# A change to a kernel

A Trainium2 kernel in raw Bass. Each change is traced through the code before it is run; then its result is given, and at the end why.

## The inputs

From the reference program:

~~~python
D_MODEL = 2048
BATCH = 1
SEQ = 256
DEPTH = 1
CHUNK = 64
EPS = 1e-6
M_HEADS = 8
M_HEAD_DIM = D_MODEL // M_HEADS
M_WIDTH = M_HEADS * M_HEAD_DIM
M_CONV = 4
A_HEADS = 8
A_QK_DIM = D_MODEL // (2 * A_HEADS * 2) * 2
A_V_DIM = 2 * A_QK_DIM
A_QK_WIDTH = A_HEADS * 2 * A_QK_DIM
A_WIDTH = A_HEADS * A_V_DIM
Q_BLOCK = 128
ALIBI_SLOPES = 2.0 ** (-8.0 * np.arange(1, A_HEADS + 1) / A_HEADS)
D_FF = 5632
FF_CONV = 3
IN_SIZES = (2 * M_WIDTH,
            M_WIDTH,
            M_WIDTH,
            2 * M_HEADS,
            A_QK_WIDTH,
            A_QK_WIDTH,
            A_WIDTH,
            2 * D_MODEL)
IN_TOTAL = int(sum(IN_SIZES))
IN_SPLITS = [int(s) for s in np.cumsum(IN_SIZES)[:-1]]
kernel_name = 'hybrid_mlstm_diffattn_convffn'
_drawn_inputs = setup_inputs
def setup_inputs(seed: int = 0) -> dict:
    key = jax.random.key(seed)
    ks = jax.random.split(key, 24)
    f32 = jnp.float32
    def nrm(k, shape, scale):
        return jax.random.normal(k, shape, f32) * scale
    def gain(k, n):
        return 1.0 + nrm(k, (DEPTH, n), 0.02)
    b_i = nrm(ks[3], (DEPTH, M_HEADS), 0.1)
    b_f = jnp.linspace(3.0, 6.0, M_HEADS, dtype=f32)[None, :] + nrm(ks[4], (DEPTH, M_HEADS), 0.1)
    return {
        'x': nrm(ks[0], (BATCH, SEQ, D_MODEL), 1.0),
        'g_pre_mix': gain(ks[1], D_MODEL),
        'w_in': nrm(ks[2], (DEPTH, D_MODEL, IN_TOTAL), D_MODEL ** -0.5),
        'b_gates': jnp.concatenate([b_i, b_f], axis=-1),
        'm_conv_w': nrm(ks[5], (DEPTH, M_CONV, 2 * M_WIDTH), M_CONV ** -0.5),
        'm_conv_b': nrm(ks[6], (DEPTH, 2 * M_WIDTH), 0.02),
        'm_head_norm': gain(ks[7], M_WIDTH),
        'lambda_q1': nrm(ks[8], (DEPTH, A_QK_DIM), 0.1),
        'lambda_k1': nrm(ks[9], (DEPTH, A_QK_DIM), 0.1),
        'lambda_q2': nrm(ks[10], (DEPTH, A_QK_DIM), 0.1),
        'lambda_k2': nrm(ks[11], (DEPTH, A_QK_DIM), 0.1),
        'a_head_norm': gain(ks[12], A_WIDTH),
        'w_branch_m': nrm(ks[13], (DEPTH, M_WIDTH, D_MODEL), M_WIDTH ** -0.5),
        'w_branch_a': nrm(ks[14], (DEPTH, A_WIDTH, D_MODEL), A_WIDTH ** -0.5),
        'w_out': nrm(ks[15], (DEPTH, D_MODEL, D_MODEL), D_MODEL ** -0.5),
        'g_post_mix': gain(ks[16], D_MODEL),
        'g_pre_ffn': gain(ks[17], D_MODEL),
        'w_up': nrm(ks[18], (DEPTH, D_MODEL, 2 * D_FF), D_MODEL ** -0.5),
        'ffn_conv_w': nrm(ks[19], (DEPTH, FF_CONV, 2 * D_FF), FF_CONV ** -0.5),
        'ffn_conv_b': nrm(ks[20], (DEPTH, 2 * D_FF), 0.02),
        'w_down': nrm(ks[21], (DEPTH, D_FF, D_MODEL), D_FF ** -0.5),
        'g_post_ffn': gain(ks[22], D_MODEL),
    }
def setup_inputs(seed=0):
    import zlib
    import numpy as np
    out = dict(_drawn_inputs(seed))
    spreads = {}
    factors = {'m_conv_b': 8.0,
     'm_head_norm': 6.09,
     'a_head_norm': 4.23,
     'g_post_mix': 3.504,
     'g_pre_ffn': 3.415,
     'ffn_conv_b': 3.428,
     'g_post_ffn': 4.887}
    for name, (base, spread) in spreads.items():
        noise = np.random.default_rng([zlib.crc32(name.encode()), seed]).standard_normal(out[name].shape)
        drawn = base * np.exp(spread * noise) if base else spread * noise
        out[name] = __import__('jax').numpy.asarray(drawn.astype(out[name].dtype))
    for name, factor in factors.items():
        out[name] = (out[name] * factor).astype(out[name].dtype)
    return out
~~~

## The kernel

This version passes the check below. Parts that the changes do not touch are left out, as marked.

~~~python
from contextlib import ExitStack
import numpy as np
import concourse.bass as bass
from concourse import mybir
F32 = mybir.dt.float32
F32R = mybir.dt.float32r
ALU = mybir.AluOpType
ACT = mybir.ActivationFunctionType
AX_X = mybir.AxisListType.X
ds = bass.ds
P = 128
T = 256
TB = T // P
D = 2048
KT = D // P
HEADS = 8
HD = D // HEADS
QKD = 128
DFF = 5632
# ... lines 20 to 29 left out
RING = 4
UNIT = 1024
PITCH = UNIT + 32
LOOKAHEAD = 3
UNITS_CHUNK = KT // 2
TURNS_MIX, U_MIX = 4, 8 * UNITS_CHUNK
TURNS_BR, U_BR = 4, 3 * UNITS_CHUNK
TURNS_OUT, U_OUT = KT // 4, 8
TURNS_UP, U_UP = DFF // 512, 2 * UNITS_CHUNK
TURNS_DOWN, U_DOWN = FT // 4, 8
BASE_MIX = 0
BASE_BR = BASE_MIX + TURNS_MIX * U_MIX
BASE_OUT = BASE_BR + TURNS_BR * U_BR
BASE_UP = BASE_OUT + TURNS_OUT * U_OUT
BASE_DOWN = BASE_UP + TURNS_UP * U_UP
UNITS = BASE_DOWN + TURNS_DOWN * U_DOWN
def away(u):
    return u % RING * PITCH
# ... lines 48 to 51 left out
def home_mix(u):
    return level_h(u) if u % U_MIX // UNITS_CHUNK in (2, 5) else away(u)
C_GPM, C_GMH, C_GAH, C_GPF = 0, 16, 32, 48
C_GB = 64
# ... lines 56 to 62 stand in the diff
PIECES = ((0, 0, HALF), (0, HALF, HALF), (1, 0, HALF), (1, HALF, HALF // 2), (1, HALF + HALF // 2, HALF // 2))
PIECES_EARLY = (0, 1, 3)
ROW_PIECES = ((0, 0, HALF), (0, HALF, HALF)) + tuple((1, c, HALF // 2) for c in range(0, D, HALF // 2))
QUARTER = D // 4
PIECES_OF = [[i for i, p in enumerate(PIECES) if p[0] == b] for b in range(TB)]
ROW_PIECES_OF = [[i for i, p in enumerate(ROW_PIECES) if p[0] == b] for b in range(TB)]
S_ID, S_ALIBI, S_TRI, S_SLOPE, S_ALL = 0, 128, 512, 640, 648
# ... lines 70 to 81 left out
def channel_rows(a):
# ... lines 83 to 85 left out
    rows = [a[n].reshape(-1, P) for n in ("g_pre_mix", "m_head_norm", "a_head_norm", "g_pre_ffn")]
# ... lines 87 to 89 left out
def build_layer(nc, x, w_in, w_branch_m, w_branch_a, w_out, g_post_mix, w_up, w_down, g_post_ffn,
# ... lines 91 to 97 left out
    with ctx:
        def sb(name, shape, dt=F32, stack=ctx):
            return stack.enter_context(nc.sbuf_tensor(name, shape, dt))
        def sem(name):
            return ctx.enter_context(nc.semaphore(name))
        raw = sb("raw", [P, RING, UNIT])
        w_hi = sb("w_hi", [P, RING * PITCH], F32R)
        w_lo = sb("w_lo", [P, RING * PITCH], F32R)
        sb("h_shift", [P, 16])
        h = sb("h", [P, 2 * KT * T + 16], F32R)
        h_hi, h_lo = (h[:, i * KT * T:(i + 1) * KT * T].rearrange("p (k t) -> p k t", t=T) for i in range(2))
        chan = sb("chan", [P, C_ALL])
        shp = sb("shp", [P, S_ALL])
        stat = sb("stat", [P, 16])
        terms = sb("terms", [P, 3, 4])
        ident = shp[:, S_ID:S_ID + P]
        mix = ExitStack()
        gm = sb("gm", [P, KT, T], stack=mix)
        hm_hi = sb("hm_hi", [P, KT, T], F32R, stack=mix)
# ... lines 117 to 145 left out
        x1 = sb("x1", [P, TB, D])
# ... lines 147 to 149 left out
        xn = sb("xn", [P, TB, D])
        gate = xn[:, 0, :].rearrange("p (t c) -> p t c", c=T)
        poly = xn[:, 1, :].rearrange("p (t c) -> p t c", c=T)
        ps = ctx.enter_context(nc.psum_tensor("ps", [P, 8, 512], F32))
        raw_loaded = [sem(f"raw_loaded{i}") for i in range(RING)]
        raw_free = sem("raw_free")
        hi_done = sem("hi_done")
        lo_done = raw_free
        pe_done = sem("pe_done")
        x_loaded = [sem(f"x_loaded{i}") for i in range(len(ROW_PIECES))]
# ... lines 160 to 165 left out
        x_ms = sem("x_ms")
        x_sum = sem("x_sum")
        x_rs = sem("x_rs")
# ... lines 169 to 174 stand in the diff
        gates_psum = sem("gates_psum")
        gates_lo = sem("gates_lo")
        gates_sb = sem("gates_sb")
# ... lines 178 to 227 left out
        gained = sem("gained")
# ... lines 229 to 237 left out
        val_read = sem("val_read")
        act_ready = sem("act_ready")
        fin_ready = sem("fin_ready")
        stored = sem("stored")
        block = ctx.enter_context(nc.Block())
        def tile_bank(k):
            return (2, 3, 4, 5, 6, 2, 3, 4)[k // 2]
        gate_a = og[:].rearrange("p t c -> p (t c)")[0:HEADS, :]
        gate_g = neg_g[:].rearrange("p h t -> p (h t)")[0:HEADS, :]
        iT = gate_a[:, 768:1024]
        gate_log, fT = gate_g[:, 768:1024], gate_g[:, 1024:1280]
        f_lo = neg_g[:].rearrange("p h t -> p (h t)")[F_ROW:F_ROW + HEADS, 1280:1536]
# ... lines 250 to 255 stand in the diff
            b, c0, n = PIECES[i]
            return tensor[:, b, c0:c0 + n]
        def row_piece(tensor, i):
            b, c0, n = ROW_PIECES[i]
            return tensor[:, b, c0:c0 + n]
        def ps_piece(i):
            b, c0, n = PIECES[i]
            return ps[:, 4 * b + c0 // 512:4 * b + (c0 + n) // 512, :].rearrange("p b c -> p (b c)")
        def rows_place(u, by_halves):
            return (u % 4, u // 4) if by_halves else (u // 2, u % 2)
        def last_split(u):
            if u < RING:
                return w_hi[:, level_ks(u):level_ks(u) + UNIT], w_lo[:, level_ks(u):level_ks(u) + UNIT]
            return h_units[0][:, u % RING, :], h_units[1][:, u % RING, :]
        def next_tile(u, first, last):
            if first:
                return {5: 4, 6: 5, 7: 6}.get(u)
            if last:
# ... lines 274 to 278 left out
        def _(sp):
            def load(n, slot, dst_src):
                sp.wait_ge(raw_free, n + 1)
                dst, src = dst_src
                sp.dma_start(dst, src).then_inc(raw_loaded[slot], 16)
# ... lines 284 to 302 left out
            for i in range(len(ROW_PIECES)):
                sp.dma_start(row_piece(gm_rows, i), row_piece(x_v, i)).then_inc(x_loaded[i], 16)
            sp.dma_start(v[:, 0, 0, 0:KT * 2 * HEADS], chan_rows[:, C_ALL:C_ALL + KT * 2 * HEADS]).then_inc(wif_loaded, 16)
# ... lines 306 to 321 left out
            for i in range(len(ROW_PIECES)):
                sp.wait_ge(fin_ready, i + 1)
                sp.dma_start(row_piece(out_v, i), row_piece(xn, i)).then_inc(stored, 16)
            sp.wait_ge(stored, 16 * len(ROW_PIECES))
        @block.gpsimd
        def _(pool):
# ... lines 328 to 332 left out
            def root(out_ap, in_ap, eps):
                n = out_ap.shape[1]
                nc.gpsimd.tensor_tensor(out_ap, in_ap, terms[:, eps, 0:n], ALU.add)
                pool.drain()
# ... lines 337 to 341 left out
            nc.gpsimd.memset(hm_hi[:, :, 0:P].bitcast(F32), 0.0).then_inc(wif_zero, 1)
# ... lines 343 to 347 left out
            def inverse_root(b, column, ready, count, out_column, done):
                pool.wait_ge(ready, count)
                nc.gpsimd.tensor_tensor(stat[:, out_column + b:out_column + b + 1], stat[:, column:column + 1],
                                        terms[:, 0, 0:1], ALU.pow).then_inc(done, 1)
# ... lines 352 to 356 left out
            src, dst = a0, a1
            for k in (1, 2, 4, 8, 16, 32, 64, 128):
                then(nc.gpsimd.tensor_tensor(dst[:, PADS:], src[:, PADS:], src[:, PADS - k:384 - k], ALU.add))
                src, dst = dst, src
# ... lines 361 to 363 left out
            src, dst = g0, g1
            for k in (1, 2, 4, 8, 16, 32, 64, 128):
# ... lines 366 to 368 left out
                src, dst = dst, src
# ... lines 370 to 382 left out
            with pool.Fori(0, TURNS_MIX) as g:
# ... lines 384 to 389 left out
                pool.drain()
                nc.gpsimd.tensor_tensor(ss[:, 8:12], ss[:, 8:12], den, ALU.add)
                pool.drain()
                root(ss[:, 12:16], ss[:, 8:12], 2).then_inc(m_rs, 1)
            for b in range(TB):
                inverse_root(b, S_MS + PIECES_OF[b][0], mix_sum, b + 1, S_RS, mix_rs)
                inverse_root(b, X_MS + ROW_PIECES_OF[b][0], x_sum, TB + b + 1, X_RS, x_rs)
            for b in range(TB):
                inverse_root(b, S_MS + PIECES_OF[b][0], mix_sum, TB + b + 1, S_RS, mix_rs)
        @block.scalar
        def _(scalar):
            def copy(out_ap, in_ap, scale=1.0):
                return nc.scalar.activation(out_ap, in_ap, ACT.Copy, scale=scale)
            def split(n4, n, slot, at):
                scalar.wait_ge(raw_loaded[slot], n4 * 16 + 16)
                scalar.wait_ge(pe_done, n + 1)
                copy(w_hi[:, at:at + UNIT], raw[:, slot, :]).then_inc(hi_done, 1)
            def split_ahead(turn, per_turn, base, u, home):
                u += LOOKAHEAD
# ... lines 409 to 424 stand in the diff
                                     accum_out=stat[:, column + i:column + i + 1]).then_inc(done, 1)
            nc.scalar.sem_inc(read_act, 2)
            nc.scalar.sem_inc(ga_read, 1)
            scalar.dma_start(shp[:, 0:S_ALIBI], consts[:, 0:S_ALIBI]).then_inc(ident_loaded, 16)
            scalar.dma_start(chan[:, 0:C_EARLY], chan_rows[:, 0:C_EARLY]).then_inc(chan_loaded, 16)
            for i in range(len(ROW_PIECES)):
                scalar.wait_ge(x_loaded[i], 16)
                squares(row_piece(gm_rows, i), i, ROW_PIECES[i], ha_hi[:].rearrange("p t c -> p (t c)"), X_MS, x_ms)
            scalar.wait_ge(wif_loaded, 16)
            scalar.wait_ge(wif_zero, 1)
# ... lines 435 to 443 stand in the diff
            scalar.dma_start(lams[:, 0:4 * QKD], lambdas.partition_broadcast(P)).then_inc(lam_loaded, 16)
            def gate_rows():
                scalar.wait_ge(gates_psum, 1)
                for part, row in ((iT, LO_ROW), (f_lo, LO_ROW + F_ROW)):
                    ins = nc.scalar.activation(part, ps[row:row + HEADS, 7, 0:T], ACT.Identity,
                                               bias=chan[row:row + HEADS, C_GB:C_GB + 1])
                ins.then_inc(gates_lo, 1)
            def gate_exponents():
                scalar.wait_ge(gates_sb, 1)
                nc.scalar.activation(gate_log, fT, ACT.Abs)
                scalar.drain()
# ... lines 455 to 457 left out
                scalar.drain()
# ... lines 459 to 461 left out
            def conv_terms(g, c, pair, dst, tiles):
                for t in tiles:
                    tile = g * 4 + (t + (KT if c == 4 else 0))
                    nc_in = ps[:, 2 * pair + t // 2, t % 2 * T:t % 2 * T + T]
                    ins = nc.scalar.activation(dst[:, t, :], nc_in, ACT.Identity, bias=chan[:, ds(tile + C_MCB, 1)],
                                               scale=chan[:, ds(tile + (C_MCW + 96), 1)])
# ... lines 468 to 477 stand in the diff
                        copy(qT[:], banks(0, 2, T)).then_inc(read_act, 1)
                    if u == 15:
                        scalar.wait_ge(pe_done, g * U_MIX + units_done(u))
                        copy(kT[:], banks(2, 2, T)).then_inc(read_act, 1)
                    if u == 23:
                        scalar.wait_ge(pe_done, g * U_MIX + units_done(u))
                        copy(v[:, :, :, 0:HD], ps[:, 0:2, :].rearrange("p b (j c) -> p b j c", j=2)).then_inc(read_act, 1)
# ... lines 485 to 493 left out
                    if u == 25:
                        scalar.wait_ge(a_probT, g + 1)
                        copy(attnT[:], ps[:, 4:6, 0:384]).then_inc(a_probT_sb, 1)
# ... lines 497 to 510 left out
                    if u in (31, 32, 39, 40):
# ... lines 512 to 514 left out
                        if t0 == 0:
                            scalar.wait_ge(pe_done, g * U_MIX + units_done(u))
# ... lines 517 to 529 left out
                    if u == 47:
                        scalar.wait_ge(pe_done, g * U_MIX + units_done(u))
                        copy(v[:, :, :, 0:HD], ps[:, 2:4, :].rearrange("p b (j c) -> p b j c", j=2)).then_inc(read_act, 1)
# ... lines 533 to 541 left out
                    if u == 55:
                        scalar.wait_ge(pe_done, g * U_MIX + units_done(u))
# ... lines 544 to 551 left out
                    if u == 63:
                        scalar.wait_ge(pe_done, g * U_MIX + units_done(u))
# ... lines 554 to 557 left out
            with scalar.Fori(0, TURNS_BR) as g:
                for u in range(U_BR):
                    split_ahead(g, U_BR, BASE_BR, u, away)
                    if u == 7:
                        scalar.wait_ge(pe_done, g * U_BR + units_done(BASE_BR + u))
                        scalar.wait_ge(y_ready, g + 1)
                        nc.scalar.activation(ga[:], banks(4, 2, T), ACT.Tanh, scale=0.5).then_inc(ga_read, 1)
            def split_last(first_unit, u):
                n = first_unit + u
                scalar.wait_ge(raw_loaded[u % RING], n // RING * 16 + 16)
                if u < RING:
                    scalar.wait_ge(pe_done, n + 1)
                copy(last_split(u)[0], raw[:, u % RING, :]).then_inc(hi_done, 1)
            def rows_phase(turns, per_turn, base, src, scale, src_ready, then_load, rest=None):
                for k in range(RING):
                    copy(ks_hi[:, k:k + 1, :], src[:, k:k + 1, :], scale=scale).then_inc(ks_h, 1)
                if rest:
                    rest()
                def turn(g, first, last):
                    for u in range(per_turn):
# ... lines 578 to 585 left out
                        if k:
                            copy(ks_hi[:, k % RING:k % RING + 1, :], src[:, ds(g * 4 + k, 1), :], scale=scale).then_inc(ks_h, 1)
# ... lines 588 to 591 left out
            def load_residual():
                scalar.dma_start(x1[:], x_v).then_inc(xres_loaded, 16)
# ... lines 594 to 597 left out
            def output_squares(i, phase):
                if i in PIECES_EARLY:
                    scalar.wait_ge(piece_done, phase * len(PIECES_EARLY) + PIECES_EARLY.index(i) + 1)
                else:
                    last = (BASE_UP, UNITS)[phase] - 1
                    scalar.wait_ge(pe_done, units_done(last if i == len(PIECES) - 1 else last - RING))
                squares(ps_piece(i), i, PIECES[i], act_flat, S_MS, ms_piece)
            def residual_squares(i):
                scalar.wait_ge(x1_ready, i + 1)
                squares(row_piece(x1, i), i, ROW_PIECES[i], act_flat[:, TB * D:], X_MS, x_ms)
            def first_up_split(u):
                scalar.wait_ge(raw_loaded[u], BASE_UP // RING * 16 + 16)
                copy(w_hi[:, away(u):away(u) + UNIT], raw[:, u, :]).then_inc(hi_done, 1)
# ... lines 611 to 615 left out
            first_up_split(0)
            first_up_split(1)
            output_squares(3, 0)
            output_squares(4, 0)
# ... lines 620 to 626 stand in the diff
                    ins = nc.scalar.activation(dst[:, t, :], ps[:, 2 * pair + t // 2, t % 2 * T:t % 2 * T + T], ACT.Identity,
                                               bias=chan[:, ds(tile + C_FCB, 1)], scale=chan[:, ds(tile + (C_FCW + 176), 1)])
                    if t % 2:
                        ins.then_inc(up_bias, 1)
            def value_terms(g):
                scalar.wait_ge(pe_done, g * U_UP + units_done(BASE_UP + U_UP - 1))
                up_terms(g, FT, 1, gate[:, 4:8, :])
            def up_turn(g, first):
                for u in range(U_UP):
                    if u or not first:
                        split_ahead(g, U_UP, BASE_UP, u, away)
                    if u == 0 and not first:
                        value_terms(g - 1)
                    if u == 7:
                        scalar.wait_ge(pe_done, g * U_UP + units_done(BASE_UP + u))
# ... lines 642 to 660 left out
        def _(vec):
            def stt(out_ap, in0, scalar, in1, op0, op1):
                return nc.vector.scalar_tensor_tensor(out=out_ap, in0=in0, scalar=scalar, in1=in1, op0=op0, op1=op1)
            def split(n, slot, at):
                vec.wait_ge(hi_done, n + 1)
                nc.vector.tensor_tensor(w_lo[:, at:at + UNIT], raw[:, slot, :],
                                        w_hi[:, at:at + UNIT].bitcast(F32), ALU.subtract).then_inc(lo_done, 1)
            def split_ahead(turn, per_turn, base, u, home):
                u += LOOKAHEAD
                split(turn * per_turn + (base + u), u % RING, home(u))
            def norm_tiles(count, gain, between):
# ... lines 672 to 693 stand in the diff
                    nc.vector.tensor_scalar(quarter_of(dst, b, q), quarter_of(src, b, q), stat[:, X_RS + b:X_RS + b + 1], None,
                                            ALU.mult).then_inc(xn_ready, 1)
            mean_square(ROW_PIECES_OF[0], X_MS, x_ms, 0, x_sum)
            normed(0, gm_rows, gm_rows, 0)
            mean_square(ROW_PIECES_OF[1], X_MS, x_ms, 0, x_sum)
            vec.wait_ge(wif_h, 1)
            for col, c0 in ((0, 0), (F_ROW, HEADS)):
# ... lines 701 to 711 stand in the diff
                nc.vector.tensor_tensor(fT, ps[F_ROW:F_ROW + HEADS, 7, 0:T], f_lo, ALU.add).then_inc(gates_sb, 1)
            lams = on[:].rearrange("p a b c -> p (a b c)")
            def lambda_dots():
                nc.vector.tensor_scalar(chan[:, C_GMH:C_GMH + KT], chan[:, C_GMH:C_GMH + KT], 0.5, None, ALU.mult)
                nc.vector.tensor_scalar(chan[:, C_GAH:C_GAH + KT], chan[:, C_GAH:C_GAH + KT], 1.0 - LAM_INIT, None,
# ... lines 717 to 719 left out
                vec.drain()
                nc.vector.reduce_sum(lam[:, 0:2], lams[:, 512:768].rearrange("p (a c) -> p a c", a=2), AX_X).then_inc(lam_dots, 1)
            def lambda_full():
                vec.wait_ge(lam_exp, 1)
                stt(lam[:, 2:3], lam[:, 1:2], -LAM_INIT, lam[:, 0:1], ALU.add, ALU.subtract)
# ... lines 725 to 729 left out
            def conv_taps(g, c, pair, dst, tiles, taps, first_tile, weight, stride):
                for j in range(1, taps):
                    for t in tiles:
                        tile = g * 4 + (first_tile + t)
                        off = t % 2 * T
                        ins = stt(dst[:, t, j:], ps[:, 2 * pair + t // 2, off:off + T - j],
                                  chan[:, ds(tile + (weight + (taps - 1 - j) * stride), 1)], dst[:, t, j:], ALU.mult, ALU.add)
                    if j < taps - 1:
                        vec.drain()
# ... lines 739 to 750 stand in the diff
                        vec.wait_ge(a_score, g * 2 + (j + 1))
                        stt(prob[:, 2 * j:2 * j + 2, :], alibi, shp[:, ds(g * 2 + (S_SLOPE + j), 1)],
                            ps[:, 4 + 2 * j:6 + 2 * j, 0:384], ALU.mult, ALU.add)
                        vec.drain()
                        nc.vector.reduce_max(mx[:, j, 0, :], prob[:, 2 * j:2 * j + 2, 0:128], AX_X)
                        nc.vector.reduce_max(mx[:, j, 1, :], prob[:, 2 * j:2 * j + 2, 128:384], AX_X)
                        vec.drain()
                        nc.vector.tensor_scalar(mx[:, j, :, :], mx[:, j, :, :], -SCALE_A, None, ALU.mult).then_inc(a_max, 1)
                    if u in (21, 23):
# ... lines 760 to 762 left out
                        vec.drain()
# ... lines 764 to 766 left out
                        vec.drain()
# ... lines 768 to 785 left out
                    if u in (31, 33, 39, 41):
# ... lines 787 to 791 left out
                        if t0 == 2:
                            vec.drain().then_inc(read_dve, 1)
                    if u in (35, 44):
                        dst = (qT if u == 35 else kT)[:].rearrange("p t c -> p (t c)")
                        vec.wait_ge(conv_tanh, g * 2 + (1 if u == 35 else 2))
                        stt(dst, flat[:, 0:4 * T], 1.0, dst, ALU.add, ALU.mult).then_inc(qk_ready, 1)
                    if u == 44:
                        vec.drain()
# ... lines 800 to 823 left out
                    if u == 59:
                        vec.wait_ge(m_onT, g + 1)
                        vec.wait_ge(read_act, g * 6 + 7)
                        stt(flat[:, 0:4 * T].rearrange("p (a b) -> p a b", a=2), og[:].rearrange("p (a t) c -> p a (t c)", a=2),
                            1.0, ps[:, 4:6, :], ALU.add, ALU.mult).then_inc(m_gated, 1)
# ... lines 829 to 840 left out
            def branch_sum(g):
                vec.wait_ge(pe_done, g * U_BR + units_done(BASE_BR + U_BR - 1))
                vec.wait_ge(ga_read, g + 2)
                stt(halves(y_tmp[:]), halves(ga[:]), 1.0, ps[:, 2:4, :], ALU.add, ALU.mult).then_inc(ba_read, 1)
                vec.drain()
                nc.vector.tensor_tensor(y[:, ds(g * 4, 4), :], y[:, ds(g * 4, 4), :], y_tmp[:], ALU.add).then_inc(y_ready, 1)
            def branch_turn(g, last):
                for u in range(U_BR):
                    split_ahead(g, U_BR, BASE_BR, u, away)
                    if u == 15:
                        vec.wait_ge(pe_done, g * U_BR + units_done(BASE_BR + u))
                        vec.wait_ge(read_act, 6 * TURNS_MIX + 2)
                        stt(halves(y[:, ds(g * 4, 4), :]), halves(gm[:, ds(g * 4, 4), :]), 1.0, ps[:, 0:2, :],
                            ALU.add, ALU.mult).then_inc(bm_read, 1)
# ... lines 855 to 859 left out
            def split_last(first_unit, u):
                vec.wait_ge(hi_done, first_unit + u + 1)
                hi, lo = last_split(u)
                nc.vector.tensor_tensor(lo, raw[:, u % RING, :], hi.bitcast(F32), ALU.subtract).then_inc(lo_done, 1)
            def rows_phase(turns, per_turn, base, src, scale, tiles_before, rest, late_rest=None):
                def lo(k, slot, count):
                    vec.wait_ge(ks_h, count)
                    stt(ks_lo[:, slot:slot + 1, :], src[:, k, :], scale, ks_hi[:, slot:slot + 1, :].bitcast(F32),
                        ALU.mult, ALU.subtract).then_inc(ks_done, 1)
# ... lines 869 to 887 left out
            def gain_piece(i, phase):
                b, c0, n = PIECES[i]
                vec.wait_ge(ms_piece, phase * len(PIECES) + i + 1)
                nc.vector.tensor_tensor(piece(xn, i), ps_piece(i), gpost[:, 0, c0:c0 + n], ALU.mult).then_inc(gained, 1)
            def residual(b, phase, dst, done):
                vec.drain()
                vec.wait_ge(mix_rs, TB * phase + b + 1)
                for i in ROW_PIECES_OF[b]:
                    stt(row_piece(dst, i), row_piece(xn, i), stat[:, S_RS + b:S_RS + b + 1], row_piece(x1, i),
                        ALU.mult, ALU.add).then_inc(done, 1)
# ... lines 898 to 901 left out
            mean_square(PIECES_OF[0], S_MS, ms_piece, 0, mix_sum)
            residual(0, 0, x1, x1_ready)
            mean_square(ROW_PIECES_OF[0], X_MS, x_ms, len(ROW_PIECES), x_sum)
            gain_piece(2, 0)
            split(BASE_UP, 0, away(0))
            gain_piece(3, 0)
            normed(0, xn, x1, TB, range(2))
# ... lines 909 to 918 stand in the diff
            def value_tail(g):
                vec.wait_ge(up_bias, g * 4 + 4)
                conv_taps(g, 1, 1, gate[:, 4:8, :], (2, 3), 3, FT, C_FCW, 88).then_inc(val_read, 1)
                vec.drain()
                stt(act[:, ds(g * 4, 4), :], gate[:, 0:4, :], 0.5, gate[:, 4:8, :], ALU.mult, ALU.mult).then_inc(act_ready, 1)
            def up_turn(g, first):
                for u in range(U_UP):
                    if u or not first:
                        split_ahead(g, U_UP, BASE_UP, u, away)
                    if u == 0 and not first:
                        value_head(g - 1)
                    if u == 2 and not first:
# ... lines 931 to 935 left out
                    if u == 11:
                        vec.wait_ge(gate_sq, g + 1)
                        nc.vector.tensor_scalar(poly[:, 0:4, :], poly[:, 0:4, :], 0.044715, 1.0, ALU.mult, ALU.add)
                        vec.drain()
# ... lines 940 to 946 left out
            rows_phase(TURNS_DOWN, U_DOWN, BASE_DOWN, act, 1.0, KT, lambda: value_head(TURNS_UP - 1),
                       lambda: value_tail(TURNS_UP - 1))
            vec.wait_ge(gpost_loaded, 32)
            for b in range(TB):
                for i in PIECES_OF[b][:-1]:
                    gain_piece(i, 1)
                mean_square(PIECES_OF[b], S_MS, ms_piece, len(PIECES), mix_sum)
                gain_piece(PIECES_OF[b][-1], 1)
                residual(b, 1, xn, fin_ready)
        @block.tensor
        def _(pe):
            def three(out_ap, stat_hi, stat_lo, mov_hi, mov_lo, start, stop):
                nc.tensor.matmul(out_ap, stat_hi, mov_hi, start=start, stop=False, skip_group_check=True)
                nc.tensor.matmul(out_ap, stat_hi, mov_lo, start=False, stop=False, skip_group_check=True)
# ... lines 961 to 975 stand in the diff
                    c = level_h(u) + kk * 512
                    for b in range(TB):
                        last = three(ps[:, 2 * pair + b, :], h_hi[:, k, b * P:(b + 1) * P], h_lo[:, k, b * P:(b + 1) * P],
# ... lines 979 to 1009 stand in the diff
                        out_ap = place(b)
                        last = nc.tensor.matmul(out_ap, weights[:, part * P:(part + 1) * P],
                                                v[:, s, j, 0:out_ap.shape[1]], start=i == 0, stop=i == len(parts) - 1)
                return last
            def heads_out():
                for t in range(4):
                    for b in range(TB):
                        last = nc.tensor.transpose(ps[:, 4 + t // 2, t % 2 * T + b * P:t % 2 * T + (b + 1) * P],
                                                   on[:, b, t // 2, t % 2 * P:(t % 2 + 1) * P], ident)
# ... lines 1019 to 1037 stand in the diff
                    if u % UNITS_CHUNK == 0:
                        if c in (5, 6):
# ... lines 1040 to 1051 stand in the diff
                        pe.wait_ge(gates_sb, 1)
                        for j in range(2):
                            for m in range(2):
                                q, k = qT[:, 2 * j + m, :], kT[:, 2 * j + m, :]
                                bank = 4 + 2 * j + m
                                nc.tensor.matmul(ps[:, bank, 0:P], q[:, 0:P], k[:, 0:P], start=True, stop=True)
                                last = nc.tensor.matmul(ps[:, bank, P:P + T], q[:, P:T], k[:, 0:T], start=True, stop=True)
                            last.then_inc(a_score, 1)
                    if u == 24:
                        pe.wait_ge(a_prob, g * 2 + 2)
                        for j in range(2):
                            for b in range(3):
                                last = nc.tensor.transpose(ps[:, 4 + j, b * P:(b + 1) * P], prob[:, 2 * j, b * P:(b + 1) * P], ident)
                        last.then_inc(a_probT, 1)
                    if u == 27:
                        pe.wait_ge(a_probT_sb, g + 1)
                        pe.wait_ge(read_act, g * 6 + 5)
                        for j in range(2):
                            last = head_values(attnT[:, j, :], j, lambda b: ps[:, 6 + j, b * HD:(b + 1) * HD])
                        last.then_inc(a_num, 1)
# ... lines 1072 to 1074 left out
                    if u == 46:
                        pe.wait_ge(qk_ready, g * 2 + 2)
                        pe.wait_ge(a_done, g + 1)
                        for j in range(2):
                            for s in range(2):
                                for dt in range(2):
                                    last = nc.tensor.matmul(ps[:, 4 + j, (0, 256)[s]:(256, 384)[s]],
                                                            kT[:, 2 * j + dt, s * P:(s + 1) * P], qT[:, 2 * j + dt, s * P:T],
                                                            start=dt == 0, stop=dt == 1)
                        last.then_inc(m_score, 1)
                    if u == 51:
                        pe.wait_ge(m_at, g + 1)
                        pe.wait_ge(read_act, g * 6 + 6)
                        for j in range(2):
                            last = head_values(prob[:, 2 + j, :], j, lambda b: ps[:, 4 + 2 * j + b, 0:HD + 1])
                        last.then_inc(m_num, 1)
# ... lines 1091 to 1109 left out
            def rows_unit(u, b, first, last, banks=range(2)):
                kslot, half = rows_place(u, first or last)
                at = away(u) if first and u < LOOKAHEAD else level_ks(u)
                hi, lo = last_split(u) if last else (w_hi[:, at:at + UNIT], w_lo[:, at:at + UNIT])
# ... lines 1114 to 1124 left out
            def rows_phase(turns, per_turn, base, tiles_before, bank_waits):
                def waits(g, u, first, last=False):
# ... lines 1127 to 1129 left out
                    if half == 0:
                        pe.wait_ge(ks_done, g * 4 + (tiles_before + k + 1))
                    ready(g * per_turn + (base + u))
                def turn(g, first):
                    for u in range(per_turn):
                        waits(g, u, first)
                        for b in range(TB):
                            ins = rows_unit(u, b, first, False)
                        ins.then_inc(pe_done, 1)
# ... lines 1139 to 1141 left out
                for i, (b, c0, n) in enumerate(PIECES):
                    banks = range(c0 % HALF // 512, (c0 % HALF + n) // 512)
                    for u in range(c0 // HALF * RING, (c0 // HALF + 1) * RING):
# ... lines 1145 to 1147 left out
                        if i not in PIECES_EARLY:
                            ins.then_inc(pe_done, 1)
                    if i in PIECES_EARLY:
                        ins.then_inc(piece_done, 1)
            def out_banks(half):
                if half == 0:
                    pe.wait_ge(ga_read, TURNS_BR + 1)
                    pe.wait_ge(bm_read, TURNS_BR + 1)
                    pe.wait_ge(m_on, TURNS_MIX)
# ... lines 1157 to 1177 stand in the diff
                up_turn(g, False)
            def down_banks(half):
                pe.wait_ge(*((gate_read, 2 * TURNS_UP + 1) if half == 0 else (val_read, TURNS_UP + 1)))
            rows_phase(TURNS_DOWN, U_DOWN, BASE_DOWN, KT, down_banks)
# ... lines 1182 to 1199 left out
~~~

## The check

Each version is built for the chip and then run in the instruction-level simulator with its race detector on. The run must end, and the outputs must be finite and agree with the reference within bounds. A version can fail by a data race, a semaphore race, a deadlock, NaN or inf, wrong values, a read of memory that it has not written, or a refusal by the build. The simulator fills memory that was never written with NaN and refuses most reads of bytes that still belong to an earlier tile.

## Change 1, to the kernel above

~~~diff
--- before.py
+++ after.py
@@ -56,7 +56,7 @@
 C_MCW, C_MCB = 65, 193
 C_FCW, C_FCB = 225, 489
 C_ALL = 577
-C_EARLY = 65
+C_EARLY = 128
 F_ROW, LO_ROW = 32, 64
 X_MS, X_RS, S_MS, S_RS = 0, 6, 8, 13
 HALF = D // 2
@@ -169,6 +169,8 @@
         xn_ready = sem("xn_ready")
         h_psum = sem("h_psum")
         h_hi_done = sem("h_hi_done")
+        first_hi = sem("first_hi")
+        first_lo = sem("first_lo")
         h_done = sem("h_done")
         wif_h = sem("wif_h")
         wif_ready = sem("wif_ready")
@@ -250,6 +252,12 @@
         wif_raw = v[:, 0, 0, 0:KT * 2 * HEADS].rearrange("p (k c) -> p k c", c=2 * HEADS)
         gm_rows = gm[:].rearrange("p (b k) t -> p b (k t)", b=TB)
         h_units = [h[:, 16 + i * KT * T:16 + (i + 1) * KT * T].rearrange("p (s c) -> p s c", c=UNIT) for i in range(2)]
+        def ends_group(k):
+            return k == 0 or k % 2 == 1
+        def begins_group(k):
+            return k == 1 or k % 2 == 0
+        def groups_with(count, k):
+            return count // KT * 9 + (k + 1 if k < 2 else k // 2 + 2)
         def quarter_of(tensor, b, q):
             return tensor[:, b, q * QUARTER:(q + 1) * QUARTER]
         def piece(tensor, i):
@@ -409,16 +417,21 @@
                 split(turn * (per_turn // RING) + (base + u) // RING, turn * per_turn + (base + u), u % RING, home(u))
             def banks(lo, n, k):
                 return ps[:, lo:lo + n, :].rearrange("p b (t c) -> p (b t) c", c=k)
-            def norm_tiles(count, gain, between=None, at=0):
+            def norm_tiles(count, gain, between):
                 for k in range(KT):
-                    if k == at and between:
-                        between()
-                    if k % 2 == 0:
-                        scalar.wait_ge(h_psum, (count + k) // 2 + 1)
+                    if k in between:
+                        between[k]()
+                    if begins_group(k):
+                        scalar.wait_ge(h_psum, groups_with(count, k))
                     ins = copy(h_hi[:, k, :], ps[:, tile_bank(k), k % 2 * T:k % 2 * T + T],
                                scale=chan[:, gain + k:gain + k + 1])
-                    if k % 2:
+                    if ends_group(k):
                         ins.then_inc(h_hi_done, 1)
+            def split_first():
+                scalar.wait_ge(raw_loaded[0], 16)
+                scalar.wait_ge(pe_done, 1)
+                copy(w_hi[:, away(0):away(0) + 512], raw[:, 0, 0:512]).then_inc(first_hi, 1)
+                copy(w_hi[:, away(0) + 512:away(0) + UNIT], raw[:, 0, 512:UNIT]).then_inc(hi_done, 1)
             def squares(src, i, place, scratch, column, done):
                 b, c0, n = place
                 nc.scalar.activation(scratch[:, b * D + c0:b * D + c0 + n], src, ACT.Square, scale=float(D) ** -0.5,
@@ -435,9 +448,8 @@
             copy(hm_hi[:, :, 0:HEADS], wif_raw[:, :, 0:HEADS])
             copy(hm_hi[:, :, F_ROW:F_ROW + HEADS], wif_raw[:, :, HEADS:]).then_inc(wif_h, 1)
             scalar.wait_ge(chan_loaded, 16)
-            norm_tiles(0, C_GPM, lambda: split(0, 0, 0, away(0)), 6)
-            split(0, 1, 1, away(1))
-            split(0, 2, 2, away(2))
+            norm_tiles(0, C_GPM, {2: split_first, 4: lambda: split(0, 1, 1, away(1)), 6: lambda: split(0, 2, 2, away(2)),
+                                  12: lambda: split(0, 3, 3, away(3))})
             scalar.dma_start(chan[:, C_EARLY:C_ALL], chan_rows[:, C_EARLY:C_ALL]).then_inc(chan_loaded, 16)
             scalar.dma_start(shp[:, S_ALIBI:S_ALL], consts[:, S_ALIBI:S_ALL]).then_inc(tables_loaded, 16)
             lams = on[:].rearrange("p a b c -> p (a b c)")
@@ -468,10 +480,11 @@
                 ins.then_inc(conv_bias, 1)
             def mix_turn(g, first):
                 for u in range(U_MIX):
-                    split_ahead(g, U_MIX, BASE_MIX, u, home_mix)
-                    if first and u == 1:
+                    if u or not first:
+                        split_ahead(g, U_MIX, BASE_MIX, u, home_mix)
+                    if first and u == 8:
                         gate_rows()
-                    if first and u == 4:
+                    if first and u == 11:
                         gate_exponents()
                     if u == 7:
                         scalar.wait_ge(pe_done, g * U_MIX + units_done(u))
@@ -620,7 +633,7 @@
             first_up_split(2)
             for i in ROW_PIECES_OF[1]:
                 residual_squares(i)
-            norm_tiles(KT, C_GPF, lambda: first_up_split(3), 10)
+            norm_tiles(KT, C_GPF, {10: lambda: first_up_split(3)})
             def up_terms(g, first_tile, pair, dst):
                 for t in range(4):
                     tile = g * 4 + (first_tile + t)
@@ -672,22 +685,27 @@
                 for k in range(KT):
                     if k in between:
                         between[k]()
-                    if k % 2 == 0:
-                        vec.wait_ge(h_hi_done, (count + k) // 2 + 1)
+                    if begins_group(k):
+                        vec.wait_ge(h_hi_done, groups_with(count, k))
                     stt(h_lo[:, k, :], ps[:, tile_bank(k), k % 2 * T:k % 2 * T + T], chan[:, gain + k:gain + k + 1],
                         h_hi[:, k, :].bitcast(F32), ALU.mult, ALU.subtract).then_inc(h_done, 1)
             nc.vector.sem_inc(raw_free, RING)
             for starts_at_one in (m_gated, y_ready, bm_read, ba_read, gate_read, val_read, act_ready):
                 nc.vector.sem_inc(starts_at_one, 1)
-            def mean_square(pieces, column, ready, before, done):
+            def partial_sum(pieces, column, ready, before, j):
                 first = stat[:, column + pieces[0]:column + pieces[0] + 1]
-                for i in pieces[1:-1]:
-                    vec.wait_ge(ready, before + i + 1)
-                    nc.vector.tensor_scalar(first, first, stat[:, column + i:column + i + 1], None, ALU.add)
-                    vec.drain()
+                vec.wait_ge(ready, before + pieces[j] + 1)
+                nc.vector.tensor_scalar(first, first, stat[:, column + pieces[j]:column + pieces[j] + 1], None, ALU.add)
+                vec.drain()
+            def full_sum(pieces, column, ready, before, done):
+                first = stat[:, column + pieces[0]:column + pieces[0] + 1]
                 i = pieces[-1]
                 vec.wait_ge(ready, before + i + 1)
                 nc.vector.tensor_scalar(first, first, stat[:, column + i:column + i + 1], EPS, ALU.add, ALU.add).then_inc(done, 1)
+            def mean_square(pieces, column, ready, before, done):
+                for j in range(1, len(pieces) - 1):
+                    partial_sum(pieces, column, ready, before, j)
+                full_sum(pieces, column, ready, before, done)
             def normed(b, dst, src, count, quarters=range(4)):
                 vec.wait_ge(x_rs, count + b + 1)
                 for q in quarters:
@@ -701,11 +719,17 @@
                 ins = nc.vector.tensor_tensor(hm_hi[:, :, LO_ROW + col:LO_ROW + col + HEADS], wif_raw[:, :, c0:c0 + HEADS],
                                               hm_hi[:, :, col:col + HEADS].bitcast(F32), ALU.subtract)
             ins.then_inc(wif_ready, 1)
-            normed(1, gm_rows, gm_rows, 0)
+            normed(1, gm_rows, gm_rows, 0, range(2))
             vec.wait_ge(chan_loaded, 16)
-            norm_tiles(0, C_GPM, {6: lambda: split(0, 0, away(0))})
-            split(1, 1, away(1))
-            split(2, 2, away(2))
+            def split_first():
+                normed(1, gm_rows, gm_rows, 0, range(2, 4))
+                for c, hi, lo, n in ((0, first_hi, first_lo, 1), (512, hi_done, lo_done, 1)):
+                    at = away(0) + c
+                    vec.wait_ge(hi, n)
+                    nc.vector.tensor_tensor(w_lo[:, at:at + 512], raw[:, 0, c:c + 512], w_hi[:, at:at + 512].bitcast(F32),
+                                            ALU.subtract).then_inc(lo, 1)
+            norm_tiles(0, C_GPM, {2: split_first, 4: lambda: split(1, 1, away(1)), 6: lambda: split(2, 2, away(2)),
+                                  12: lambda: split(3, 3, away(3))})
             def gate_sums():
                 vec.wait_ge(gates_lo, 1)
                 nc.vector.tensor_tensor(iT, ps[0:HEADS, 7, 0:T], iT, ALU.add)
@@ -739,12 +763,12 @@
                 return ins
             def mix_turn(g, first):
                 for u in range(U_MIX):
-                    split_ahead(g, U_MIX, BASE_MIX, u, home_mix)
-                    if first and u == 2:
+                    if u or not first:
+                        split_ahead(g, U_MIX, BASE_MIX, u, home_mix)
+                    if first and u == 9:
                         gate_sums()
-                    if first and u == 3:
                         lambda_dots()
-                    if first and u == 6:
+                    if first and u == 13:
                         lambda_full()
                     if u in (18, 20):
                         j = (u - 18) // 2
@@ -909,10 +933,18 @@
             mean_square(PIECES_OF[1], S_MS, ms_piece, 0, mix_sum)
             gain_piece(4, 0)
             residual(1, 0, x1, x1_ready)
-            normed(0, xn, x1, TB, range(2, 4))
-            mean_square(ROW_PIECES_OF[1], X_MS, x_ms, len(ROW_PIECES), x_sum)
-            normed(1, xn, x1, TB)
-            norm_tiles(KT, C_GPF, {at: (lambda u=u: split(BASE_UP + u, u, away(u))) for u, at in ((1, 4), (2, 6), (3, 10))})
+            residual_sums = ROW_PIECES_OF[1], X_MS, x_ms, len(ROW_PIECES)
+            normed(0, xn, x1, TB, range(2, 3))
+            partial_sum(*residual_sums, 1)
+            normed(0, xn, x1, TB, range(3, 4))
+            partial_sum(*residual_sums, 2)
+            full_sum(*residual_sums, x_sum)
+            normed(1, xn, x1, TB, range(2))
+            def second_split():
+                split(BASE_UP + 1, 1, away(1))
+                normed(1, xn, x1, TB, range(3, 4))
+            norm_tiles(KT, C_GPF, {2: lambda: normed(1, xn, x1, TB, range(2, 3)), 4: second_split,
+                                   6: lambda: split(BASE_UP + 2, 2, away(2)), 8: lambda: split(BASE_UP + 3, 3, away(3))})
             def value_head(g):
                 vec.wait_ge(up_bias, g * 4 + 3)
                 conv_taps(g, 1, 1, gate[:, 4:8, :], (0, 1), 3, FT, C_FCW, 88)
@@ -961,15 +993,16 @@
                 return nc.tensor.matmul(out_ap, stat_lo, mov_hi, start=False, stop=stop, skip_group_check=True)
             def ready(n):
                 pe.wait_ge(lo_done, n + 1 + RING)
-            def unit_channels(u, pair, a_hi_t, a_lo_t):
-                for kk in range(2):
+            def unit_channels(u, pair, a_hi_t, a_lo_t, rows=range(2)):
+                for kk in rows:
                     k = 2 * (u % UNITS_CHUNK) + kk
                     for t in range(4):
                         c = away(u) + kk * 512 + t * P
                         last = three(ps[:, 2 * pair + t // 2, t % 2 * T:t % 2 * T + T],
                                      w_hi[:, c:c + P], w_lo[:, c:c + P], a_hi_t[:, k, :], a_lo_t[:, k, :],
                                      start=k == 0 and t % 2 == 0, stop=k == KT - 1)
-                last.then_inc(pe_done, 1)
+                if 1 in rows:
+                    last.then_inc(pe_done, 1)
             def unit_tokens(u, pair):
                 for kk in range(2):
                     k = 2 * (u % UNITS_CHUNK) + kk
@@ -979,31 +1012,31 @@
                                      w_hi[:, c:c + 512], w_lo[:, c:c + 512],
                                      start=k == 0, stop=k == KT - 1)
                 last.then_inc(pe_done, 1)
-            EARLY, WARM, KEEP_WARM = 10, 8, 44
+            EARLY, FIRST = 10, 8
             def tile(src, count, k, b):
                 if k % 4 == 0:
                     pe.wait_ge(xn_ready, count // KT * 8 + 4 * b + k // 4 + 1)
                 ins = nc.tensor.transpose(ps[:, tile_bank(k), k % 2 * T + b * P:k % 2 * T + (b + 1) * P],
                                           src[:, b, k * P:(k + 1) * P], ident)
-                if b and k % 2:
+                if b and ends_group(k):
                     ins.then_inc(h_psum, 1)
-            def early_tiles(src, count):
-                for k in range(EARLY):
-                    if count and k in (4, 8):
-                        pe.wait_ge(gained, 3 if k == 4 else 4)
-                    if count and k == WARM:
-                        for i in range(KEEP_WARM):
-                            again = i % WARM
-                            nc.tensor.transpose(ps[:, tile_bank(again), again % 2 * T:again % 2 * T + P],
-                                                src[:, 0, again * P:(again + 1) * P], ident)
-                    tile(src, count, k, 0)
-                for k in range(EARLY):
-                    tile(src, count, k, 1)
+            def again(src, times):
+                for i in range(times):
+                    k = i % FIRST
+                    nc.tensor.transpose(ps[:, tile_bank(k), k % 2 * T:k % 2 * T + P], src[:, 0, k * P:(k + 1) * P], ident)
             def late_tiles(src, count, k):
                 pe.wait_ge(h_done, count + k - EARLY + 2)
                 for kk in (k, k + 1):
                     tile(src, count, kk, 0)
                     tile(src, count, kk, 1)
+            def tiles_before(src, count, u):
+                if u == 1:
+                    for k in range(FIRST, EARLY):
+                        tile(src, count, k, 1)
+                    late_tiles(src, count, 10)
+                if u == 2:
+                    late_tiles(src, count, 12)
+                    late_tiles(src, count, 14)
             def head_values(weights, j, place):
                 for b, parts in ((0, ((0, 0),)), (1, ((1, 0), (2, 1)))):
                     for i, (part, s) in enumerate(parts):
@@ -1019,19 +1052,19 @@
                 return last
             nc.tensor.sem_inc(pe_done, RING)
             pe.wait_ge(ident_loaded, 16)
-            early_tiles(gm_rows, 0)
+            for i in range(18):
+                nc.tensor.transpose(ps[:, 0, 0:P], ident, ident)
+            for k in range(EARLY):
+                tile(gm_rows, 0, k, 0)
+            again(gm_rows, 8)
+            for k in range(FIRST):
+                tile(gm_rows, 0, k, 1)
             pe.wait_ge(wif_ready, 1)
-            for k in range(KT):
-                if k in (2, 4, 6):
-                    late_tiles(gm_rows, 0, 8 + k)
-                if k == 6:
-                    ready(0)
-                    unit_channels(0, 0, h_hi, h_lo)
+            def gate_tile(k):
                 pe.wait_ge(h_done, k + 1)
                 nc.tensor.matmul(ps[:, 7, 0:T], hm_hi[:, k, 0:P], h_hi[:, k, :], start=k == 0, stop=False, skip_group_check=True)
-                last = nc.tensor.matmul(ps[:, 7, 0:T], hm_hi[:, k, 0:P], h_lo[:, k, :], start=False, stop=k == KT - 1,
+                return nc.tensor.matmul(ps[:, 7, 0:T], hm_hi[:, k, 0:P], h_lo[:, k, :], start=False, stop=k == KT - 1,
                                         skip_group_check=True)
-            last.then_inc(gates_psum, 1)
             for g in range(TURNS_MIX):
                 for u in range(U_MIX):
                     c = u // UNITS_CHUNK
@@ -1040,12 +1073,23 @@
                             pe.wait_ge(read_dve, g * 2 + (c - 4))
                         else:
                             pe.wait_ge(read_act, g * 6 + (c + 1 if c < 5 else 6))
-                    if g or u:
-                        ready(g * U_MIX + (BASE_MIX + u))
-                        if c in (2, 5):
-                            unit_tokens(u, c % 2)
-                        else:
-                            unit_channels(u, c % 2, h_hi, h_lo)
+                    if g == 0 and u < UNITS_CHUNK:
+                        tiles_before(gm_rows, 0, u)
+                        for k in (2 * u, 2 * u + 1):
+                            last = gate_tile(k)
+                        if u == UNITS_CHUNK - 1:
+                            last.then_inc(gates_psum, 1)
+                    if g == 0 and u == 0:
+                        pe.wait_ge(first_lo, 1)
+                        unit_channels(0, 0, h_hi, h_lo, range(0, 1))
+                        ready(0)
+                        unit_channels(0, 0, h_hi, h_lo, range(1, 2))
+                        continue
+                    ready(g * U_MIX + (BASE_MIX + u))
+                    if c in (2, 5):
+                        unit_tokens(u, c % 2)
+                    else:
+                        unit_channels(u, c % 2, h_hi, h_lo)
                     if u == 17:
                         pe.wait_ge(read_act, g * 6 + 4)
                         pe.wait_ge(m_gated, g + 1)
@@ -1157,21 +1201,27 @@
                 else:
                     pe.wait_ge(ba_read, TURNS_BR + 1)
             rows_phase(TURNS_OUT, U_OUT, BASE_OUT, 0, out_banks)
-            early_tiles(xn, KT)
+            for k in range(EARLY):
+                if k in (4, 8):
+                    pe.wait_ge(gained, 3 if k == 4 else 4)
+                if k == FIRST:
+                    again(xn, 44)
+                tile(xn, KT, k, 0)
+            for k in range(FIRST):
+                tile(xn, KT, k, 1)
             def up_turn(g, first):
                 for u in range(U_UP):
                     if u == 0:
                         pe.wait_ge(gate_read, g * 2 + 1)
                     if u == 8:
                         pe.wait_ge(val_read, g + 1)
+                    ready(g * U_UP + (BASE_UP + u))
                     if first and u < UNITS_CHUNK:
-                        pe.wait_ge(h_done, KT + 2 * u + 2)
-                    if first and u == 0:
-                        late_tiles(xn, KT, 10)
-                    if first and u == 1:
-                        late_tiles(xn, KT, 12)
-                        late_tiles(xn, KT, 14)
-                    ready(g * U_UP + (BASE_UP + u))
+                        tiles_before(xn, KT, u)
+                        for kk in range(2):
+                            pe.wait_ge(h_done, KT + 2 * u + kk + 1)
+                            unit_channels(u, 0, h_hi, h_lo, range(kk, kk + 1))
+                        continue
                     unit_channels(u, u // UNITS_CHUNK, h_hi, h_lo)
             up_turn(0, True)
             with pe.Fori(1, TURNS_UP) as g:
~~~

### Trace

1. Hunks in order.
- `C_EARLY` 65 to 128: split point of the two `chan` DMAs (`chan_loaded`).
- New semaphores `first_hi`, `first_lo`.
- `ends_group`, `begins_group`, `groups_with`: new counting of `h_psum` and `h_hi_done`.
- Scalar `norm_tiles` uses the groups; `split_first` copies unit 0 in halves.
- Scalar first call: splits of units 0 to 3 at k=2,4,6,12.
- Scalar `mix_turn`: skips `split_ahead` at first u=0; `gate_rows` to u=8, `gate_exponents` to u=11.
- Scalar second `norm_tiles`: dict form.
- Vector `norm_tiles` waits by groups; `mean_square` split in two helpers.
- Vector first phase: `normed(1)` in halves, splits at k=2,4,6,12.
- Vector `mix_turn`: gate and lambda steps to u=9, 13.
- Vector second phase: interleaved sums; split of unit BASE_UP+3 at k=8 (was 10).
- PE: `unit_channels` rows, `tile`, `again`, `tiles_before`, 18 warm-up transposes into bank 0, `gate_tile`, first mix turn, first up turn.

2. `C_EARLY`. Columns 65 to 127 move to the first DMA; both still cover 0:577, and `chan_loaded` still ends at 32. Closed.

3. Group counts. `ends_group` holds at k=0,1,3,...,15: 9 increments per phase. `groups_with(0,k)`: k=0 gives 1, k=1 gives 2, k=2 gives 3 (posted after tile 3), k=8 gives 6 (tile 9), k=14 gives 9 (tile 15). With count 16 add 9. PE posts in `tile(...,b=1)` in the order 0..7, 8, 9, 10..15. The counts match the tiles.

4. PSUM banks. `tile_bank(k)`: k=0,1 bank 2; 2,3 bank 3; 4,5 bank 4; 6,7 bank 5; 8,9 bank 6; 10,11 bank 2; 12,13 bank 3; 14,15 bank 4. Tiles 0 and 1 share bank 2, columns 0:256 and 256:512. Before the change every increment covered a whole bank (`if b and k % 2`). Now k=0 is its own group.

5. First trips on bank 2, phase one.
- PE: `for k in range(FIRST): tile(gm_rows, 0, k, 1)`. k=0 writes `ps[:,2,128:256]` and increments `h_psum` to 1. k=1 follows with no wait (`k % 4 == 0` false) and writes `ps[:,2,384:512]`.
- Scalar k=0: `wait_ge(h_psum, 1)`, then `copy(h_hi[:,0,:], ps[:,2,0:256])`, `h_hi_done` to 1.
- Does anything order the scalar read of bank 2 against the PE write of tile 1 in bank 2? The PE transpose waits on nothing from the scalar engine; the scalar read waits only for count 1. No line orders them.
- Scalar k=1: waits `h_psum` 2, reads `ps[:,2,256:512]`. Vector k=0: `wait_ge(h_hi_done, 1)`, reads `ps[:,2,0:256]` in `stt(h_lo...)`. The vector read is released by the scalar k=0 copy finishing, the scalar read by `h_psum` 2, and neither waits on the other. Two engines read bank 2 on all 128 partitions at once.
- The Trainium skill, "PSUM — Partial Sum Buffer", states that any two different engines on one bank and quadrant collide, at disjoint columns and read against read included, and that guards go by bank, not by address. In the old code the vector waited for the odd tile's copy before touching the bank and the scalar waited for both tiles' transposes. Both guards are gone for bank 2.
- The bytes are disjoint, so an address-level view shows no fault; by the bank rule these are two unordered conflicts, present in both phases (`xn` tiles repeat it with counts 10 and 11).

6. Warm-up transposes. Bank 0, `ps[:,0,0:P]`, after `ident_loaded`; the next writer is `unit_channels(0,0,...)` with `start` at k=0, t=0, on the same engine, where matmuls complete in program order per the Trainium skill, "TensorE: Matmul & The Clock Gate". `again` rewrites b=0 halves before any `h_psum` increment. No other engine is on those banks yet.

7. Deadlock in phase one? `xn_ready`: block 0 gives 1..4, `range(2)` gives 5, 6, vector `split_first` at k=2 gives 7, 8. PE b=1 needs 5 at k=0, 6 at k=4, 7 at k=8 (u=1), 8 at k=12 (u=2). Tiles 0..7 need only 6.
- Scalar: k=0,1, `split_first` (`pe_done` 1, preset to RING=4), k=2,3, split 1 (`pe_done` 2), k=4,5, split 2 (3), k=6,7; k=8 needs `h_psum` 6, from PE u=1.
- PE u=0: `h_done` 1, 2; `first_lo` 1; `ready(0)` needs `lo_done` 5, posted by vector `split_first`. Met.
- PE u=1: tiles 8, 9; `late_tiles(10)` waits `h_done` 2, freeing bank 2; `h_done` 3, 4; `ready(1)` from vector k=4.
- PE u=2: `late_tiles(12)` waits 4, `late_tiles(14)` waits 6; `ready(2)` from vector k=6.
- u=3: `ready(3)` from k=12; scalar k=12 split needs `pe_done` 4 and follows k=11, whose `h_psum` 7 came at u=1.
- u=7: `h_done` 16; `ready(4..7)` come from mix turn u=1..4, scalar needing `pe_done` 5..8, posted by units 0..3. `gates_psum` at u=7 precedes scalar u=8. No cycle.

8. Unit 0 halves. `hi_done` and `lo_done` each rise once for unit 0, on the second half. The first half's subtract waits `first_hi`; PE row 0 reads columns 0:512 after `first_lo`. The reload of slot 0 waits `raw_free` 5, posted by the second subtract; the first subtract precedes it on the vector FIFO. `h_hi[:,k]` reads are covered by `gate_tile`'s `h_done` waits for k=2u, 2u+1. `pe_done` is posted once per unit (`if 1 in rows`).

9. Phase two, split of BASE_UP+3. Vector k=8 waits `hi_done` for it; scalar posts at k=10, after its k=8, 9 copies, which need `h_psum` 15 from PE `tiles_before` at u=1. PE u=1 needs `ready(BASE_UP+1)` (vector k=4) and `xn_ready` 8+4+2+1=15 (vector k=2: block 0 gives 9..12, then 13, 14, 15, 16 at k=4). `first_up_split` waits only on `raw_loaded[3]`. `late_tiles(10)` waits `h_done` 18; u=2 waits 20, 22, all before vector k=8. The chain resolves.

10. Sums. `partial_sum` j=1,2 then `full_sum` over pieces 2..5 repeat the old adds, each with `vec.drain()`. `normed(0)` reads `X_RS`, other columns. Values unchanged.

11. Moved gate and lambda steps. `gate_rows` u=8, `gate_sums` u=9, `gate_exponents` u=11 keep their semaphores; PE waits `gates_sb` at u=17 before bank 7 is rewritten. The scalar line that posts `lam_exp` and the pool gate chain are left out. `lambda_full` at u=13 follows u=11.

12. Weighing. Counts, waits and values hold in steps 2, 3 and 6 to 11. The one fault is step 5: bank 2 is read by the scalar engine while the PE writes tile 1 there, and then by scalar and vector together, with no ordering line on any schedule. It is met at the very first tile. The accesses are to disjoint columns, so a purely address-level check would let the version through; under the bank rule the forecast is a PSUM bank conflict reported as a data race.

Verdict before the run: it fails with a data race (chance of passing: 36 in 100).

### Result

The version failed with a data race.

~~~text
PsumBankConflict: PSUM bank conflict (core 0): Activation READ(ps) and the earlier PE WRITE(ps) both use PSUM bank 2, partitions 0-31, and nothing orders them: the earlier instruction is PE instruction #38 and engine Activation is only synchronized with PE instructions through #37.
Prior Instruction I-5052 :  PE Matmult out=[dt.float32@ps_set+1408:[[4096, 128], [1, 128]]] in=[dt.float32@shp_set:[[648, 128], [1, 128]], dt.float32@gm_set+2176:[[4096, 128], [1, 128]]] start_tensor_calc=True stop_tensor_calc=True is_transpose=True tile_size=(128, 128) tile_position=(0, 0)  update:S[h_psum]++1
Current Instruction I-1291 : ACT Activation wait:S[h_psum]>=1 out=[dt.float32r@h_set:[[8208, 128], [1, 256]]] in=[dt.float32@ps_set+1024:[[4096, 128], [1, 256]], 0, dt.float32@chan_set:[[577, 128], [1, 1]], 0] func=ActivationFunctionType.Copy  update:S[h_hi_done]++1
~~~

## Trying a fix

Step 5 found this: Activation's wait `h_psum>=1` covers PE only through #37, tile 0's transpose, while #38, tile 1's, writes bank 2 at offset 1408, column 384. Posting, waiting and counting must go by whole banks again, for `h_psum` and `h_hi_done` alike, in both phases.

~~~diff
--- before.py
+++ after.py
@@ -254,9 +254,9 @@
         h_units = [h[:, 16 + i * KT * T:16 + (i + 1) * KT * T].rearrange("p (s c) -> p s c", c=UNIT) for i in range(2)]
         def ends_group(k):
-            return k == 0 or k % 2 == 1
+            return k % 2 == 1
         def begins_group(k):
-            return k == 1 or k % 2 == 0
+            return k % 2 == 0
         def groups_with(count, k):
-            return count // KT * 9 + (k + 1 if k < 2 else k // 2 + 2)
+            return (count + k) // 2 + 1
         def quarter_of(tensor, b, q):
             return tensor[:, b, q * QUARTER:(q + 1) * QUARTER]
~~~

Each group is now one bank: the scalar engine starts after both tiles' transposes, and the vector engine after both copies. Each phase posts eight increments, so the second starts at 9. Tiles 0 to 7 still need only `xn_ready` 6 or 14, and the splits, halves and late tiles keep their order, so no cycle appears. What remains is a race in the moved gate steps or in left-out lines that the early stop hid. Chance of passing: 85 in 100.

The patched version passed the check.

The run confirms that pairing the tiles by bank removes the reported conflict and that no hidden one stops the check; it was not run on a chip. The patch cures the fault in both phases, since the three helpers serve both. It gives up the separate group for tile 0, and with it the overlap of that tile's copy with tile 1's transpose. The split halves and moved splits stay, each not proven alone.

## Why change 1 failed

The rule comes from the Trainium skill, "PSUM — Partial Sum Buffer": two engines may not use one bank and quadrant at once, even at disjoint columns. Before the change, `if b and k % 2` and its scalar counterpart posted only after both tiles of a bank. On a chip an overlap raises `PSUM_COLLISION` and can return wrong reads (not run).

The trace in hindsight. Step 5 decided it. Its second fault, scalar tile 1 against vector tile 0 in bank 2, was not reported; the patched version lacks it, because `h_hi_done` again rises only after both copies of a bank. Step 10's "each with `vec.drain()`" is false: two of the three adds drain, and `full_sum` ends in `then_inc(done, 1)`. Step 12's doubt is settled: the check goes by bank, not address. Step 2 (readers of `chan`), step 8 (the call of `load` for slot 0) and step 11 (`lam_exp`, pool gate chain) rested partly on left-out lines.

To carry over. When a change makes a semaphore signal PSUM tiles in smaller groups, map each group to its bank. A wait must order any two accesses by different engines to the same bank and quadrant, whatever the columns and even when both are reads.
